# A change to a kernel

A Trainium2 kernel in Tile. Each change is traced through the code before it is run; then its result is given, and at the end why.

## The inputs

From the reference program:

~~~python
D_MODEL = 1024
BATCH = 1
SEQ = 1024
DEPTH = 1
GRID_W = 64
CTX_LEN = 256
HEAD_DIM = 64
ROPE_THETA = 10000.0
NORM_EPS = 1e-6
F32 = jnp.float32
A_HEADS = 4
A_QK = HEAD_DIM
A_V = 2 * HEAD_DIM
A_QBLOCK = 128
B_HEADS = 4
B_DK = HEAD_DIM // 2
B_DV = HEAD_DIM
B_GATE_RANK = 16
B_GATE_TAU = 16.0
B_CHUNK = 64
C_HEADS = 4
C_DH = HEAD_DIM
NA_ROWS = 8
NA_COLS = 16
A_WIDTH = A_HEADS * A_V
B_WIDTH = B_HEADS * B_DV
C_WIDTH = C_HEADS * C_DH
MIX_WIDTH = A_WIDTH + B_WIDTH + C_WIDTH
IN_SIZES = (A_HEADS * 2 * A_QK, A_HEADS * 2 * A_QK, A_WIDTH,
            B_HEADS * B_DK, B_HEADS * B_DK, B_WIDTH, B_WIDTH, 2 * B_GATE_RANK,
            C_WIDTH, C_WIDTH, C_WIDTH)
IN_WIDTH = sum(IN_SIZES)
N_GROUPS = 4
EXPERTS_PER_GROUP = 8
N_EXPERTS = N_GROUPS * EXPERTS_PER_GROUP
TOP_K = 2
EXPERT_HIDDEN = 512
MOE_BLOCK = 128
kernel_name = 'hybrid_prefix_diffusion_trunk'
_drawn_inputs = setup_inputs
def setup_inputs(seed: int = 0) -> dict:
    key = jax.random.key(seed)
    ks = jax.random.split(key, 23)
    D = D_MODEL
    def nrm(k, shape, s):
        return jax.random.normal(k, shape, F32) * s
    return {
        'x': nrm(ks[0], (BATCH, SEQ, D), 1.0),
        'c': nrm(ks[1], (BATCH, D), 1.0),
        'ctx': nrm(ks[2], (BATCH, CTX_LEN, D), 1.0),
        'c_ctx': nrm(ks[3], (D,), 1.0),
        'w_mod': nrm(ks[4], (DEPTH, D, 6 * D), 0.5 * D ** -0.5),
        'b_mod': nrm(ks[5], (DEPTH, 6 * D), 0.02),
        'norm1_g': 1.0 + nrm(ks[6], (DEPTH, D), 0.02),
        'norm2_g': 1.0 + nrm(ks[7], (DEPTH, D), 0.02),
        'w_in': nrm(ks[8], (DEPTH, D, IN_WIDTH), D ** -0.5),
        'w_out': nrm(ks[9], (DEPTH, MIX_WIDTH, D), MIX_WIDTH ** -0.5),
        'diff_lambda': nrm(ks[10], (DEPTH, 4, A_QK), 0.1),
        'diff_sub_g': 1.0 + nrm(ks[11], (DEPTH, A_V), 0.02),
        'gla_w_decay': nrm(ks[12], (DEPTH, 2, B_GATE_RANK, B_HEADS * B_DK), B_GATE_RANK ** -0.5),
        'gla_b_decay': nrm(ks[13], (DEPTH, 2, B_HEADS * B_DK), 0.1),
        'gla_norm_g': 1.0 + nrm(ks[14], (DEPTH, B_DV), 0.02),
        'na_rel_bias': nrm(ks[15], (DEPTH, C_HEADS, 2 * NA_ROWS - 1, 2 * NA_COLS - 1), 0.02),
        'w_router_group': nrm(ks[16], (DEPTH, D, N_GROUPS), D ** -0.5),
        'b_router_group': nrm(ks[17], (DEPTH, N_GROUPS), 0.01),
        'w_router_expert': nrm(ks[18], (DEPTH, D, N_EXPERTS), D ** -0.5),
        'b_router_expert': nrm(ks[19], (DEPTH, N_EXPERTS), 0.01),
        'w_expert_up': nrm(ks[20], (DEPTH, N_EXPERTS, D, 2 * EXPERT_HIDDEN), D ** -0.5),
        'w_expert_down': nrm(ks[21], (DEPTH, N_EXPERTS, EXPERT_HIDDEN, D), EXPERT_HIDDEN ** -0.5),
        'final_g': 1.0 + nrm(ks[22], (D,), 0.02),
    }
def setup_inputs(seed=0):
    import zlib
    import numpy as np
    out = dict(_drawn_inputs(seed))
    spreads = {}
    factors = {'norm1_g': 8.0,
     'norm2_g': 4.216,
     'diff_lambda': 3.938,
     'diff_sub_g': 29.65,
     'gla_w_decay': 2.784,
     'gla_b_decay': 7.327,
     'gla_norm_g': 8.0,
     'na_rel_bias': 184.585,
     'b_router_group': 21.416,
     'b_router_expert': 21.74,
     'final_g': 24.428}
    for name, (base, spread) in spreads.items():
        noise = np.random.default_rng([zlib.crc32(name.encode()), seed]).standard_normal(out[name].shape)
        drawn = base * np.exp(spread * noise) if base else spread * noise
        out[name] = jnp.asarray(drawn.astype(out[name].dtype))
    for name, factor in factors.items():
        out[name] = (out[name] * factor).astype(out[name].dtype)
    return out
~~~

## The kernel

This version passes the check below. Parts that the changes do not touch are left out, as marked.

~~~python
import numpy as np
from contextlib import ExitStack
import concourse.bass as bass
import concourse.tile as tile
from concourse import mybir
from concourse.bass import ds
F32 = mybir.dt.float32
F32R = mybir.dt.float32r
I32 = mybir.dt.int32
U32 = mybir.dt.uint32
AF = mybir.ActivationFunctionType
OP = mybir.AluOpType
AX = mybir.AxisListType
PSUM = bass.MemoryType.PSUM
DRAM = bass.MemoryType.DRAM
D = 1024
T = 1024
L = 256
TL = T + L
NT = 8
NTL = 10
EPS = 1e-6
E = 32
H = 512
CAP = 128
SP = 3
BP1, BET, BHT, BH2, BX1, BPEV = 2, 1, 1, 2, 2, 2
IH2 = 4
QENG = "avva"
ENG = "vvpvvppvapvapvvv"
W = [75.41, 40.8, 46.34, 55.14, 99.69, 109.74, 95.03]
RE = 7
RW = 34
# ... lines 34 to 39 stand in the diff
DRAIN = 30
LATE = 3
HL = 1
START = """
Lx.0.4 Lm.0 Lx.4.8 R.0 Lm.1 Lw q.3 q.2 q.1 C.0 q.0 x.0.4 w q.5 q.6 q.7 q.4 h.0.0 x.4.8 a.0.0
R.1 h.1.0 Lx.8.10 C.1 q.9 h.2.0 h.3.1 Lm.2 R.2 q.8 h.0.1 h.1.1 x.8.10 Lm.3 C.2 h.2.1 h.3.0 a.1.0 a.0.1 h.1.2
h.2.2 a.2.0 a.1.1 h.4.0 a.2.1 h.0.2 h.4.1 S.3.0 a.3.0 h.3.2 a.3.1 C.3 S.3.1 h.5.1 h.5.0 h.4.2 w a.4.1 S.3.4 h.6.1
# ... lines 47 to 53 stand in the diff
v.31 p3.6 place.4 router.5 nb.7 p2.6 norm2.6 ma.7 q1a.7 h0.6 h1.6 q0a.7 mb.7 q0b.7 table.4 q1b.7 choose.5 router.6
a0.7 h0.7 a1.7 rank.5 h1.7 norm2.7 choose.6 place.5 router.7 table.5 rank.6 place.6 H.7 choose.7 rank.7 table.6
place.7 table.7
"""
def body(nc, tc, d, tap=None, upto=None):
    tap = tap or {}
    ctx = ExitStack()
    def out_tap(name, ap):
        if name in tap:
            nc.sync.dma_start(tap[name], ap)
    def dmab(t, src):
        nc.sync.dma_start(t, src)
    G = ctx.enter_context(tc.tile_pool(name="G", bufs=1))
    DR = ctx.enter_context(tc.tile_pool(name="DR", bufs=1, space=DRAM))
    QS = DR.tile([4, 32, 8, T], F32, name="QS")
    KS = DR.tile([4, 32, 8, TL], F32, name="KS")
    VA = DR.tile([TL, 512], F32, name="VA")
    CQ = DR.tile([2, 128, T], F32, name="CQ")
    CK = DR.tile([2, 128, TL], F32, name="CK")
    VN = DR.tile([TL, 256], F32, name="VN")
    MR = DR.tile([2, 4, 512], F32, name="MR")
    H2 = DR.tile([T, D], F32, name="H2")
# ... lines 76 to 81 stand in the diff
        ri, vi = r.bitcast(I32), v.bitcast(I32)
        yield eng.tensor_scalar(ri, vi, -0.5, 1597463007.0, op0=OP.mult, op1=OP.add)
        for _ in range(3):
            yield eng.tensor_mul(t, r, r)
            if eng is nc.vector:
                yield eng.scalar_tensor_tensor(t, t, -0.5, v, op0=OP.mult, op1=OP.mult)
                yield eng.scalar_tensor_tensor(r, t, 1.5, r, op0=OP.add, op1=OP.mult)
            else:
# ... lines 90 to 94 left out
    def copy(c, o, i):
        nc.scalar.copy(o, i) if c == "a" else eng(c).tensor_copy(o, i)
    def run(g):
        for _ in g:
            pass
    def rsqrt(v, r, t, eng=nc.vector):
        run(rsqrt_steps(v, r, t, eng))
    def bcast_rows(src_row_ap, n):
        return bass.AP(tensor=src_row_ap.tensor, offset=src_row_ap.offset, ap=[[0, 128], [1, n]])
# ... lines 104 to 108 left out
    wps = [None, WP.enter_context(tc.tile_pool(name="wa", bufs=1, side="right"))]
    BQ = ExitStack()
    bq = BQ.enter_context(tc.tile_pool(name="bq", bufs=1, side="right"))
    qbT = bq.tile([128, T], F32, name="qbT")
# ... lines 113 to 117 left out
    wps[0] = HP.enter_context(tc.tile_pool(name="wb", bufs=1))
# ... lines 119 to 122 left out
    def load_w(c0, later=False):
        wp = wps[turns.pop(0)]
        wh = wp.tile([128, 8, 256], F32R, name="wh")
        wl = wp.tile([128, 8, 256], F32R, name="wl")
        def parts():
            for z in range(2):
                s = slice(4 * z, 4 * z + 4)
# ... lines 130 to 146 left out
    ps1 = P1.enter_context(tc.tile_pool(name="ps1", bufs=2, space=PSUM))
# ... lines 148 to 154 left out
    nc.scalar.activation(ce, cc, AF.Exp, scale=-1.0)
# ... lines 156 to 189 left out
        pr = ps1.tile([128, 512], F32, name="pt")
# ... lines 191 to 195 left out
    def mod_cols(i, a=None, row=None):
        pm = ps1.tile([128, 2, 2, 2], F32, name="pm", bufs=1)
        for m in range(2):
            for j in range(2):
                cs = slice(128 * j, 128 * j + 128)
# ... lines 201 to 229 left out
    def h_make(k, ci):
        t0, n = TCH[ci]
        s = 1 if ci == 2 else 0
        pt = ps1.tile([128, 512], F32, name="pt")
# ... lines 234 to 240 left out
    def qk_add(k, ci):
        t0, n = TCH[ci]
        ks = [int(x[0]) for x in pieces if int(x[1]) == ci]
# ... lines 244 to 252 left out
    rows, sums, wst = {}, {}, {}
# ... lines 254 to 286 left out
    for (c, ci), ps in pq.items():
# ... lines 288 to 316 left out
        ps = pj.tile([128, 512], F32, name="pj")
# ... lines 318 to 327 left out
        ps = pj.tile([128, 512], F32, name="pj")
# ... lines 329 to 416 left out
    def stage_a():
# ... lines 418 to 424 left out
        st["p"] = ST2.enter_context(tc.tile_pool(name="st3", bufs=2))
# ... lines 426 to 429 left out
        w, job, before = nxt, job_rb, None
# ... lines 431 to 453 left out
        live = set(range(len(gens)))
# ... lines 455 to 463 left out
    st["p"] = ST.enter_context(tc.tile_pool(name="st2", bufs=2))
    SM = ExitStack()
    mm = SM.enter_context(tc.tile_pool(name="mm", bufs=1))
    PB = ExitStack()
    pb = PB.enter_context(tc.tile_pool(name="pb", bufs=1, space=PSUM))
# ... lines 469 to 506 left out
        pt = pb.tile([128, 512], F32, name="pl", bufs=2)
        nc.tensor.transpose(pt[:32, :128], bmT, ident)
        rows = mm.tile([32, 128], F32, name="rows")
# ... lines 510 to 513 left out
    def gen_s():
        S1 = ExitStack()
        bs = S1.enter_context(tc.tile_pool(name="bs", bufs=1, side="right"))
# ... lines 517 to 549 left out
        bs = S2.enter_context(tc.tile_pool(name="bt", bufs=2, side="right"))
        grow = bs.tile([128, 256], F32, name="grow", bufs=1)
        dmab(grow, bass.AP(tensor=d["gla_g"].tensor, offset=d["gla_g"].offset, ap=[[0, 128], [0, 4], [1, 64]]))
# ... lines 553 to 593 left out
                cur = bs.tile([128, 64], F32, name="s0")
# ... lines 595 to 605 left out
        for n_, (z, (c0, c1, seq)) in enumerate(flat):
# ... lines 607 to 626 left out
    def gen_l():
# ... lines 628 to 756 left out
        def readout(g):
# ... lines 758 to 770 left out
            def turn(cg, c):
                pt = pb.tile([128, 512], F32, name="pl", bufs=2)
# ... lines 773 to 775 left out
            for c in range(GT):
                cg = g * GT + c
                o3 = oB[:, c, :].rearrange("p (a b) -> p a b", b=64)
# ... lines 779 to 791 left out
        for n_, (g, lv, hm) in enumerate(levels):
# ... lines 793 to 808 left out
    def gen_c():
# ... lines 810 to 862 left out
                s = c2.tile([128, 640], F32, name="cs", bufs=3)
# ... lines 864 to 875 left out
        def trans(hp_, w, j):
            s = prob[hp_, w][j]
            pt = pc.tile([128, 640], F32, name="cps")
# ... lines 879 to 899 left out
        for n_ in range(len(pairs) + 2):
# ... lines 901 to 916 left out
        return bass.AP(tensor=mrf.tensor, offset=mrf.offset + i * D, ap=[[0, 128], [1, D]])
# ... lines 918 to 927 left out
    def wout_early(row):
        hi = wps[1].tile([128, 8, 256], F32R, name="wh").rearrange("p (k a) f -> p k (a f)", k=2)
        lo = wps[1].tile([128, 8, 256], F32R, name="wl").rearrange("p (k a) f -> p k (a f)", k=2)
# ... lines 931 to 939 left out
    def wout(row):
        o3 = late["o3"]
        hi = o3.tile([128, 2, D], F32R, name="whh")
        lo = o3.tile([128, 2, D], F32R, name="whl")
        for k in range(2):
            raw = o3.tile([128, D], F32, name="raw", bufs=2)
            dmab(raw, d["w_out"][row + 128 * k:row + 128 * k + 128, :])
            eng(ENG[14]).tensor_mul(raw, raw, late["m2"])
            wout_part(k, hi, lo, raw)
        return hi, lo
    def gen_o(rows_of, hi, lo, last=False):
        o1, x1 = late["o1"], late["x1"]
        for t in range(NT):
            mix = rows_of(t)
            mh = o1.tile([128, 2, 128], F32R, name="mh", bufs=2)
            ml = o1.tile([128, 2, 128], F32R, name="ml", bufs=2)
            nc.scalar.copy(mh, mix)
            eng(ENG[15]).tensor_sub(ml, mix, mh.bitcast(F32))
            for n in range(2):
                cs = slice(512 * n, 512 * n + 512)
                ps = pj.tile([128, 512], F32, name="pj")
                for k in range(2):
                    nc.tensor.matmul(ps, lhsT=mh[:, k, :], rhs=hi[:, k, cs], start=(k == 0), stop=False)
                    nc.tensor.matmul(ps, lhsT=mh[:, k, :], rhs=lo[:, k, cs], start=False, stop=False)
                    nc.tensor.matmul(ps, lhsT=ml[:, k, :], rhs=hi[:, k, cs], start=False, stop=(k == 1))
                nc.vector.tensor_add(x1[:, t, cs], ps, x1[:, t, cs])
                if last and n:
                    nc.scalar.dma_start(X1[t * 128:(t + 1) * 128, :], x1[:, t, :])
# ... lines 968 to 971 left out
    A = ExitStack()
    O1 = ExitStack()
    qtl = {}
    def load_q(t, g):
        q = qtl[t, g] = late["aq"].tile([128, 2, 4, 128], F32R, name="aq")
        for z in range(2):
            src = QS[2 * z:2 * z + 2].rearrange("z i q t -> (z i) q t")[:, 4 * g:4 * g + 4, t * 128:(t + 1) * 128]
            for half in range(2):
                dmab(q[64 * half:64 * half + 64, z].bitcast(F32), src)
    def last_steps():
        ST.__exit__(None, None, None)
        HP.__exit__(None, None, None)
        late["xp"] = xp = Xp.__enter__()
        late["tabs"] = (xp.tile([128, 192], F32, name="iot"), xp.tile([128, 2, NT], F32, name="gate"),
                        xp.tile([128, NT, 9], F32, name="gmx"), xp.tile([128, 2, NT], F32, name="eid"),
# ... lines 987 to 993 stand in the diff
        late["aq"] = A.enter_context(tc.tile_pool(name="aq", bufs=2))
        late["o1"] = o1 = O1.enter_context(tc.tile_pool(name="o1", bufs=1))
        late["x1"] = x1 = O1.enter_context(tc.tile_pool(name="x1", bufs=1)).tile([128, NT, D], F32, name="x1")
        for t in range(NT):
            dmab(x1[:, t, :], d["x"][t * 128:(t + 1) * 128, :])
    def load_a():
        aps = late["aps"]
        late["kk"] = kk = [aps[i // 2].tile([128, TL], F32R, name=f"ak{i}") for i in range(8)]
# ... lines 1002 to 1017 left out
    mixC = McS.__enter__().tile([128, 2, T], F32, name="mixC")
    CS = ExitStack()
    c2 = CS.enter_context(tc.tile_pool(name="c2", bufs=2, side="right"))
    pc = CS.enter_context(tc.tile_pool(name="pc", bufs=2, space=PSUM))
    merge((main, W[5]), (gen_c(), W[6]))
    out_tap("mixB", mixB.rearrange("p t j q -> p j t q"))
    out_tap("mixC", mixC)
    CS.__exit__(None, None, None)
    O3 = ExitStack()
    late["o3"] = O3.enter_context(tc.tile_pool(name="o3", bufs=1, side="right"))
# ... lines 1028 to 1037 left out
    if upto == "o1":
        nc.sync.dma_start(d["out"], X1)
# ... lines 1040 to 1043 left out
    xp, kk, va = late["xp"], late["kk"], late["va"]
    iot, gate, gmx, eid, rk, sidx, gidx, sido, gido, bexp, novt, lg, run_, acc, g01 = late["tabs"]
    dmab(iot, d["iota"])
    cio, cio99, cgrp = iot[:, 0:128], iot[:, 128:160], iot[:, 160:192]
    V = nc.vector
    a2 = A.enter_context(tc.tile_pool(name="a2", bufs=2))
# ... lines 1050 to 1052 left out
    rws.extend(Rp.enter_context(tc.tile_pool(name=f"rw{i}", bufs=1, side="right")) for i in range(RE))
# ... lines 1054 to 1061 left out
    dmab(lamv, bass.AP(tensor=dl.tensor, offset=dl.offset, ap=[[0, 128], [64, 4], [1, 64]]))
# ... lines 1063 to 1113 left out
    def ring():
        rws.append(rws.pop(0))
        return rws[-1].tile([128, D], F32, name="wraw")
# ... lines 1117 to 1135 left out
        nc.scalar.activation(p_, u.s[m], AF.Exp, bias=u.nm[:, m:m + 1], accum_out=accu)
    def a_mix(u):
        nm, (p0, p1) = u.nm, u.p
# ... lines 1139 to 1141 left out
    def a_trans(u, c0, nn):
        if c0 == 0:
            u.eT = a2.tile([128, TL], F32, name="eT", bufs=BET)
        pt = apt()
# ... lines 1146 to 1161 left out
    class Til:
# ... lines 1163 to 1166 left out
        def small(self, name, shape, bufs=2):
            return w2.tile([128] + shape, F32, name=name, bufs=bufs)
        def norm(self, a=0, b=4):
            ss = self.ss[:, :, a:b]
            v = self.small("nv", [4])[:, :b - a]
            r = self.small("nr", [2, 4])[:, :, :b - a]
            W = self.eng
            if W is V:
                yield V.scalar_tensor_tensor(v, ss[:, 1], EPS, ss[:, 1], op0=OP.mult, op1=OP.mult)
                yield V.scalar_tensor_tensor(v, ss[:, 0], 1.0 / 128, v, op0=OP.mult, op1=OP.add)
            else:
                yield W.tensor_mul(v, ss[:, 1], ss[:, 1])
                yield W.tensor_scalar(v, v, EPS, None, op0=OP.mult)
                yield W.tensor_scalar(r[:, 1], ss[:, 0], 1.0 / 128, None, op0=OP.mult)
                yield W.tensor_add(v, v, r[:, 1])
            yield from rsqrt_steps(v, r[:, 0], r[:, 1], W)
            for h in range(a, b):
                yield W.tensor_scalar(self.oA[:, h, :], self.oA[:, h, :], r[:, 0, h - a:h - a + 1], None, op0=OP.mult)
        def mixt(self, a=0, b=4):
# ... lines 1186 to 1188 left out
            pt = apt()
# ... lines 1190 to 1195 left out
            cs = slice(128 * a, 128 * b)
            nc.scalar.activation(self.m[:, cs], pt[:, cs], AF.Copy, scale=gsub)
            nc.scalar.copy(self.mh[:, cs], self.m[:, cs])
        def low(self, a=0, b=4, eng=nc.gpsimd):
            cs = slice(128 * a, 128 * b)
            eng.tensor_sub(self.ml[:, cs], self.m[:, cs], self.mh[:, cs].bitcast(F32))
        def proj_heads(self, ps, n, k0, k1):
            cs = slice(512 * n, 512 * n + 512)
# ... lines 1204 to 1208 left out
        def add_x1(self, ps, n):
# ... lines 1210 to 1212 left out
            cs = slice(512 * n, 512 * n + 512)
# ... lines 1214 to 1216 left out
        def proj(self, n, ps=None):
            ps = apt()[:, :256] if ps is None else ps
            cs = slice(256 * n, 256 * n + 256)
# ... lines 1220 to 1224 left out
            if self.t < NT - 2:
                ev = self.small("pev", [256], BPEV)
# ... lines 1227 to 1234 left out
        def norm2(self):
            last = self.t == NT - 1
            W = V if last else nc.gpsimd
            h2, s2 = self.h2, self.s2
# ... lines 1239 to 1252 left out
        def late_h2(self):
            h2, x, r = self.h2, self.x1, self.r2[:, 0:1]
            rows = slice(self.t * 128, (self.t + 1) * 128)
# ... lines 1256 to 1264 left out
        def ht(self, g, pt=None, eng=None):
# ... lines 1266 to 1330 left out
        def table(self, pt, out=None):
# ... lines 1332 to 1356 left out
    man.enter_context(tc.manual_schedule(engines={ET.PE, ET.DVE, ET.Activation}))
    t4, t5, t6, t7 = tl[4:]
    raws = {}
    for i in range(DRAIN):
# ... lines 1361 to 1377 left out
        if 8 <= i < 8 + RE:
            early.append(rws[i - 8].tile([128, D], F32, name="wraw"))
            e_, k_ = divmod(i - 8, 8)
# ... lines 1381 to 1414 left out
        if "rank" in todo:
            t_ = todo["rank"]
# ... lines 1417 to 1420 left out
        if "router" in todo:
            t_ = todo["router"]
# ... lines 1423 to 1437 left out
    def last_step(what, n):
        t_ = tl[min(n, NT - 1)]
        if what in ("s0", "s1"):
# ... lines 1441 to 1445 left out
        elif what in ("x0", "x1"):
# ... lines 1447 to 1449 left out
        elif what in ("T0", "T4"):
# ... lines 1451 to 1471 left out
        elif what in ("p0", "p1", "p2", "p3"):
# ... lines 1473 to 1479 left out
        elif what in ("a0", "a1"):
            t_.add_x1(St[0], int(what[1]))
        elif what in ("h0", "h1"):
# ... lines 1483 to 1496 left out
        what, n = x.split(".")
# ... lines 1498 to 1511 left out
    def overflow_tables(cid):
        def bc(ap2, n):
            return ap2[:, :, None].to_broadcast([128, NT, n])
        def rt_(name, shape, dt=F32, bufs=1):
            return e1.tile([128] + shape, dt, name=name, bufs=bufs)
        ge = rt_("ge", [NT, 4])
        V.tensor_tensor(ge, lg[:, :, 0:4], bc(gmx[:, :, 0], 4), op=OP.subtract)
# ... lines 1519 to 1522 left out
        V.tensor_reduce(pg, ge, axis=AX.X, op=OP.add)
# ... lines 1524 to 1531 left out
        ds_ = rt_("ds", [NT])
        V.tensor_scalar(ds_, dd, 1.0, None, op0=OP.add)
# ... lines 1534 to 1536 left out
        V.tensor_mul(gate[:, 0, :], ds_, pg)
# ... lines 1538 to 1540 left out
        V.tensor_mul(gate[:, 1, :], ds_, pg)
        yield
        ci32 = rt_("ci32", [E], I32)
        V.tensor_scalar(ci32, run_, 127.0, None, op0=OP.add)
        yield
        V.tensor_scalar(ci32, ci32, 7, None, op0=OP.arith_shift_right)
        yield
        ob = rt_("ob", [E])
        V.tensor_copy(ob, ci32)
        yield
        V.tensor_scalar(ob, ob, -1.0, 0.0, op0=OP.add, op1=OP.max)
        yield
        oin = rt_("oin", [E])
        one_ = rt_("one_", [E])
        nc.gpsimd.memset(one_, 1.0)
        yield
        V.tensor_tensor_scan(oin, one_, ob, 0.0, op0=OP.mult, op1=OP.add)
        yield
# ... lines 1559 to 1565 stand in the diff
                        op=OP.is_le)
        yield
        bs = e1.tile([1, NOV], F32, name="bs")
        V.tensor_reduce(bs, be, axis=AX.X, op=OP.add)
        yield
        V.tensor_scalar(bs, bs, float(E - 1), None, op0=OP.min)
        yield
        V.tensor_copy(bexp, bs)
        yield
        OH = rt_("OH", [NT, E])
        col = rt_("col", [2, NT])
        for j in range(2):
            V.tensor_tensor(OH, cio99[:, None, :].to_broadcast([128, NT, E]), bc(eid[:, j, :], E), op=OP.is_equal)
            yield
            V.tensor_tensor(OH, OH, oex[:, None, :].to_broadcast([128, NT, E]), op=OP.mult)
            yield
            V.tensor_reduce(col[:, j, :], OH, axis=AX.X, op=OP.add)
            yield
        ri = rt_("ri", [2, NT], I32)
        rq = rt_("rq", [2, NT])
        sl = rt_("sl", [2, NT])
        V.tensor_copy(ri, rk)
        yield
        V.tensor_scalar(ri, ri, 7, None, op0=OP.arith_shift_right)
# ... lines 1590 to 1592 left out
        V.scalar_tensor_tensor(sl, rq, -128.0, rk, op0=OP.mult, op1=OP.add)
# ... lines 1594 to 1596 left out
        V.tensor_scalar(rq, rq, 0.0, -999.0, op0=OP.is_equal, op1=OP.mult)
# ... lines 1598 to 1600 left out
        ptab = pe.tile([128, 4, 128], F32, name="ept")
        ptf = ptab.rearrange("p a b -> p (a b)")[:, :NOV]
        hot = {}
        for n_ in range(2 * NT + 2):
            if n_ > 1:
                m_ = n_ - 2
                nc.tensor.matmul(ptf, lhsT=hot[m_][0], rhs=hot[m_][1], start=(m_ == 0), stop=(m_ == 2 * NT - 1))
            if n_ < 2 * NT:
                j, t = divmod(n_, NT)
                hot[n_] = rt_("ohr", [128], bufs=3), rt_("ohc", [NOV], bufs=3)
                V.tensor_scalar(hot[n_][0], cio, sl[:, j, t:t + 1], None, op0=OP.is_equal)
# ... lines 1612 to 1614 left out
        V.tensor_scalar(sido, ptf, 8192.0, None, op0=OP.add)
# ... lines 1616 to 1618 left out
    rws = [Ex.enter_context(tc.tile_pool(name=f"rw{i}", bufs=1)) for i in range(RE, RW)] + rws
    sp = Ex.enter_context(tc.tile_pool(name="sp", bufs=SP))
    e1 = Ex.enter_context(tc.tile_pool(name="e1", bufs=1))
    e2 = Ex.enter_context(tc.tile_pool(name="e2", bufs=2))
    pe = Ex.enter_context(tc.tile_pool(name="pe", bufs=2, space=PSUM))
    pd = Ex.enter_context(tc.tile_pool(name="pd", bufs=1, space=PSUM))
    m5 = e1.tile([128, D], F32, name="m5")
    xgs = [e1.tile([128, D], F32, name=f"xg{i}") for i in range(2)]
    gU, gU01, sU = gidx.bitcast(U32), g01.bitcast(U32), sidx.bitcast(U32)
    def e_load(src, n):
        out = []
        for kk in range(n):
            out.append(ring())
            nc.sync.dma_start(out[kk], src[:, kk, :])
        return out
    def split(raw):
        hi = sp.tile([128, D], F32R, name="whi")
        lo = sp.tile([128, D], F32R, name="wlo")
        nc.scalar.copy(hi, raw)
        nc.vector.tensor_sub(lo, raw, hi.bitcast(F32))
        return hi, lo
    def e_gather(gi_, xg):
        nc.gpsimd.indirect_dma_start(out=xg, out_offset=None, in_=H2,
                                     in_offset=bass.IndirectOffsetOnAxis(ap=gi_, axis=0),
                                     bounds_check=T - 1, oob_is_err=False)
    def x_tiles():
        return (e2.tile([128, 8, 128], F32R, name="xh", bufs=1), e2.tile([128, 8, 128], F32R, name="xl", bufs=1))
    def e_turn(src, n, h, l, g):
        pt = pe.tile([128, 4, 128], F32, name="ept")
        for i in range(4):
            nc.tensor.transpose(pt[:, i, :], src[:, (4 * g + i) * 128:(4 * g + i + 1) * 128], ident)
        gs = slice(4 * g, 4 * g + 4)
        nc.scalar.copy(h[:, gs, :], pt)
        nc.vector.tensor_sub(l[:, gs, :], pt, h[:, gs, :].bitcast(F32))
    def e_mm(ps, k, nk, w, a):
        hi, lo = w
        ah, al = a
        for n in range(2):
            cs = slice(512 * n, 512 * n + 512)
            nc.tensor.matmul(ps[:, cs], lhsT=ah[:, k, :], rhs=hi[:, cs], start=(k == 0), stop=False)
            nc.tensor.matmul(ps[:, cs], lhsT=ah[:, k, :], rhs=lo[:, cs], start=False, stop=False)
            nc.tensor.matmul(ps[:, cs], lhsT=al[:, k, :], rhs=hi[:, cs], start=False, stop=(k == nk - 1))
    def e_silu(pu):
        sg = e2.tile([128, 512], F32, name="sg", bufs=1)
        nc.scalar.activation(sg, pu[:, 0:512], AF.Sigmoid)
        nc.vector.tensor_mul(sg, sg, pu[:, 0:512])
        nc.vector.tensor_mul(sg, sg, pu[:, 512:])
        return sg
    def a_tiles():
        return (e2.tile([128, 4, 128], F32R, name="ah", bufs=1), e2.tile([128, 4, 128], F32R, name="al", bufs=1))
    def e_scatter(py, si_, last=False):
        y = e2.tile([128, D], F32, name="y", bufs=2)
        if last:
            nc.scalar.copy(y[:, 0:512], py[:, 0:512])
# ... lines 1673 to 1682 stand in the diff
        kind, e = blocks[b]
        if j < RE:
            loaded[j] = early[j]
        else:
# ... lines 1687 to 1694 stand in the diff
    xts, dgs, fgs = [], [], []
    def kept():
# ... lines 1697 to 1718 stand in the diff
        for j in range(RW):
            load_tile(j)
# ... lines 1721 to 1734 stand in the diff
        e_turn(xgs[0], 8, *xs[0], 1)
        for j in range(1, SP):
            split_next(j)
        e_gather(gU[:, 2:3], xgs[0])
        nc.scalar.dma_start(m5, mrow(3))
        cid2 = e1.tile([128, 2, NT], F32, name="cid2")
# ... lines 1741 to 1756 stand in the diff
                ps = (pe.tile([128, D], F32, name="epu"), None)[0] if kind == 0 else pd.tile([128, D], F32, name="epy")
# ... lines 1758 to 1843 stand in the diff
    ctx.close()
LAM_INIT = 0.8 - 0.6 * 1.0
_SIZES = (512, 512, 512, 128, 128, 256, 256, 32, 256, 256, 256)
_OFF = [0]
for _s in _SIZES:
    _OFF.append(_OFF[-1] + _s)
def _columns():
    o = dict(zip(("qa", "ka", "va", "qb", "kb", "vb", "rb", "gb", "qn", "kn", "vn"), _OFF))
    r = np.arange
    def rot(base):
        out = []
        for p in range(2):
            for lo in (0, 16):
                for q in range(4):
                    b = base + (4 * p + q) * 64
                    out += [b + lo + r(16), b + 32 + lo + r(16)]
# ... lines 1860 to 1864 left out
    for _, c in parts:
        offs.append(n)
        n += len(c)
    return np.concatenate([c for _, c in parts]), tuple(offs)
PERM, OFFS = _columns()
def _constants():
    f4 = np.float32
    p = np.arange(128)
    c = {"ident": np.eye(128, dtype=f4)}
    inv = np.power(f4(10000.0), -(np.arange(16, dtype=f4) / f4(16))).astype(f4)
    t = np.arange(T)
    ang = np.concatenate([(t // 64).astype(f4)[:, None] * inv, (t % 64).astype(f4)[:, None] * inv], 1).T.astype(f4)
# ... lines 1877 to 1880 left out
    for hm in (1, 2, 4, 8, 16):
        r = p[:, None] % 32
        masks.append((r // (2 * hm) == q[None] // (2 * hm)) & (r // hm != q[None] // hm))
# ... lines 1884 to 1886 left out
    for w in range(8):
# ... lines 1888 to 1890 left out
        rs, cs = np.clip(r - 4, 0, 8), np.clip(q - 8, 0, 48)
# ... lines 1892 to 1949 left out
~~~

## The check

Each version is built for the chip and then run in the instruction-level simulator with its race detector on. The run must end, and the outputs must be finite and agree with the reference within bounds. A version can fail by a data race, a semaphore race, a deadlock, NaN or inf, wrong values, a read of memory that it has not written, or a refusal by the build. The simulator fills memory that was never written with NaN and refuses most reads of bytes that still belong to an earlier tile. Tile gives a tile its slot at its first write; tiles of one tag take their slots in the order in which the code first writes them, while other ready work may be reordered; a deadlock over slots is found when the kernel is built. The race detector takes semaphore waits and drains, with what follows from them, as order. Queue order serves between TensorE's matmuls and transposes, except in the row-tile case below; on another engine it does not order a compute instruction's write after an earlier compute instruction's read, whatever the distance. It also counts as data races, when nothing orders them, two engines on one PSUM bank and 32-partition quadrant, reads included; two matmuls from different row tiles of one tiling mode into one bank and quadrant; and two Pool instructions in which different Q7 cores both read or both write the same 16 partitions, the cores being counted from each operand's start partition. A wait on an engine's compute instruction covers its earlier compute instructions. Most reads of SBUF or PSUM bytes last written under another tensor's name are refused, padding included.

## Change 1, to the kernel above

~~~diff
--- before.py
+++ after.py
@@ -34,6 +34,7 @@
 NOV = 16
 TCH = [(0, 512), (512, 512), (1024, 256)]
 NSLOT = (E + NOV) * CAP
+HOLD = 2
 def stage_names():
     return ["mod", "proj", "b", "c", "a", "out", "route", "moe"]
 LAGS = dict(norm=1, mixt=3, p0=4, p1=5, p2=6, p3=7, norm2=7, ht0=8, ht1=9, router=10, rank=12, table=14)
@@ -47,7 +48,6 @@
 S.3.2 a.4.0 h.6.0 a.5.0 h.7.0 a.4.2 a.1.2 h.7.1 a.2.2 a.6.0 a.7.0 h.6.2 h.5.2 a.6.1 h.7.2 S.3.3 S.3.6 S.3.5 a.3.2 a.7.1
 a.5.1 a.5.2 N a.7.2 a.6.2 S.3.7 a.0.2
 """
-FINAL = "p0 p1 s0 p2 s1 r01 o0 p3 s2 o1 p4 s3 r23 o2 p5 s4 o3 p6 s5 r45 u4 p7 s6 o5 r6 h7 r7 o6 o7"
 LAST = """
 s0.30 T0.28 table.3 m.29 s1.30 x1.30 T4.28 p2.5 T8.28 T0.29 x0.30 v.28 s0.31 T4.29 s1.31 m.30 x0.31 T8.29 router.4
 choose.4 p3.5 mixt.6 v.29 norm2.5 T0.30 T8.30 x1.31 m.31 T4.30 v.30 p0.6 na.7 rank.4 T0.31 T4.31 T8.31 h0.5 h1.5 p1.6
@@ -76,6 +76,7 @@
     X1 = DR.tile([T, D], F32, name="X1")
     YS = DR.tile([2 * T, D], F32, name="YS")
     TB = DR.tile([NSLOT, 1], I32, name="TB")
+    GTE = [DR.tile([T, 1], F32, name=f"GTE{i}") for i in range(HOLD)]
     ident = G.tile([128, 128], F32, name="ident")
     dmab(ident, d["ident"])
     def rsqrt_steps(v, r, t, eng):
@@ -987,7 +988,7 @@
                         xp.tile([128, 2, NT], F32, name="rk"), xp.tile([128, E], I32, name="sidx"),
                         xp.tile([128, E], I32, name="gidx"), xp.tile([128, NOV], I32, name="sido"),
                         xp.tile([128, NOV], I32, name="gido"), xp.tile([1, NOV], I32, name="bexp"),
-                        xp.tile([1, 1], I32, name="novt"), xp.tile([128, NT, 36], F32, name="lg"),
+                        xp.tile([1, 2], I32, name="novt"), xp.tile([128, NT, 36], F32, name="lg"),
                         xp.tile([128, E], F32, name="run"), xp.tile([128, E], F32, name="acc"),
                         xp.tile([128, 2], I32, name="g01"))
         late["aps"] = [A.enter_context(tc.tile_pool(name=f"ap{h}", bufs=1)) for h in range(4)]
@@ -1559,7 +1560,9 @@
         oex = rt_("oex", [E])
         V.tensor_sub(oex, oin, ob)
         yield
-        V.tensor_copy(novt, oin[0:1, E - 1:E])
+        V.tensor_copy(novt[:, 0:1], oin[0:1, E - 1:E])
+        yield
+        V.tensor_scalar(novt[:, 1:2], oin[0:1, E - 1:E], 1.0, None, op0=OP.min)
         yield
         be = e1.tile([1, NOV, E], F32, name="be")
         V.tensor_tensor(be, oin[0:1, None, :].to_broadcast([1, NOV, E]), cio[0:1, :NOV, None].to_broadcast([1, NOV, E]),
@@ -1673,10 +1676,15 @@
             nc.vector.tensor_copy(y[:, 512:], py[:, 512:])
         else:
             nc.scalar.copy(y, py)
+        return y_scatter(y, si_)
+    def y_scatter(y, si_):
         return nc.gpsimd.indirect_dma_start(out=YS, out_offset=bass.IndirectOffsetOnAxis(ap=si_, axis=0),
                                             in_=y, in_offset=None, bounds_check=2 * T - 1, oob_is_err=False)
-    blocks = [x for e in range(E) for x in ((0, e), (1, e - 1)) if x[1] >= 0] + [(1, E - 1)]
+    ME = E - HOLD
+    blocks = [x for e in range(ME) for x in ((0, e), (1, e - 1)) if x[1] >= 0] + [(1, ME - 1)]
+    blocks += [(kind, e) for kind in range(2) for e in range(ME, E)]
     stream = [(b, k) for b, (kind, e) in enumerate(blocks) for k in range((8, 4)[kind])]
+    NM = 12 * ME
     loaded, pieces, xs, sgs, acts, scat = {}, {}, {}, {}, {}, []
     def load_tile(j):
         b, k = stream[j]
@@ -1687,8 +1695,11 @@
             loaded[j] = ring()
             src = (d["w_up"], d["w_down"])[kind][e, 128 * k:128 * k + 128, :]
             (nc.gpsimd if RW - LATE <= j < RW else nc.sync).dma_start(loaded[j], src)
+        if j == len(stream) - 1:
+            for t in range(NT):
+                load_x1(t, nc.sync)
     def split_next(j):
-        if j < len(stream):
+        if j < NM:
             pieces[j] = split(loaded.pop(j))
             if j + RW < len(stream):
                 load_tile(j + RW)
@@ -1697,22 +1708,68 @@
         x2 = ring()
         rws.pop()
         return x2
-    def load_ends(e):
-        if e == E - 3:
-            fgs.append(kept())
-            nc.gpsimd.dma_start(fgs[0], bcast_rows(d["final_g"], D))
-        for t in range(4) if e == E - 3 else range(4, NT):
-            load_x1(t, nc.gpsimd)
-    def gate_diagonals():
-        for j in range(2):
-            dgs.append(kept().rearrange("p (t q) -> p t q", t=NT))
-            for t in range(NT):
-                nc.scalar.activation(dgs[j][:, t, :], ident, AF.Copy, scale=gate[:, j, t:t + 1])
-                yield
     def load_x1(t, eng):
         x2 = kept()
         eng.dma_start(x2, X1[t * 128:(t + 1) * 128, :])
         xts.append(x2)
+    def small(name, shape):
+        return e1.tile([128] + shape, F32, name=name)
+    gm = small("gm", [2, NT])
+    gs = small("gs", [HOLD])
+    Ph = []
+    def held_gates():
+        hold, few, held = small("hold", [2, NT]), small("few", [2, NT]), small("held", [HOLD, NT])
+        V.tensor_scalar(few, rk, float(CAP), None, op0=OP.is_lt)
+        yield
+        V.tensor_mul(few, few, gate)
+        yield
+        V.tensor_copy(gm, gate)
+        yield
+        nc.gpsimd.memset(gs, 0.0)
+        for i in range(HOLD):
+            V.tensor_scalar(hold, eid, float(ME + i - 99), None, op0=OP.is_equal)
+            yield
+            V.tensor_mul(hold, hold, few)
+            yield
+            V.tensor_sub(gm, gm, hold)
+            yield
+            V.tensor_add(held[:, i, :], hold[:, 0, :], hold[:, 1, :])
+            yield
+            nc.gpsimd.dma_start(GTE[i].rearrange("(t p) o -> p (t o)", p=128), held[:, i, :])
+        tk, tok = small("tk", [HOLD]), small("tok", [HOLD, NT])
+        V.tensor_copy(tk, gidx[:, ME:E])
+        yield
+        for i in range(HOLD):
+            V.tensor_scalar(tok[:, i, :], cio[:, :NT], -128.0, tk[:, i:i + 1], op0=OP.mult, op1=OP.add)
+            yield
+        for _ in range(12):
+            yield
+        for i in range(HOLD):
+            nc.gpsimd.indirect_dma_start(out=gs[:, i:i + 1], out_offset=None, in_=GTE[i],
+                                         in_offset=bass.IndirectOffsetOnAxis(ap=gU[:, ME + i:ME + i + 1], axis=0),
+                                         bounds_check=T - 1, oob_is_err=False)
+            yield
+        held_tok.append(tok)
+    def held_places():
+        for i in range(HOLD):
+            Ph.append(kept().bitcast(F32R).rearrange("p (t q) -> p t q", t=NT))
+            for t in range(NT):
+                nc.gpsimd.tensor_scalar(Ph[i][:, t, :], cio, held_tok[0][:, i, t:t + 1], None, op0=OP.is_equal)
+    held_tok = []
+    def turn32(src, n, dst, g):
+        pt = pe.tile([128, 4, 128], F32, name="ept")
+        for i in range(4):
+            nc.tensor.transpose(pt[:, i, :], src[:, (4 * g + i) * 128:(4 * g + i + 1) * 128], ident)
+        (nc.vector.tensor_copy if g else nc.scalar.copy)(dst[:, 4 * g:4 * g + 4, :], pt)
+    def mm32(ps, k, nk, w, a):
+        for n in range(2):
+            cs = slice(512 * n, 512 * n + 512)
+            nc.tensor.matmul(ps[:, cs], lhsT=a[:, k, :], rhs=w[:, cs], start=(k == 0), stop=(k == nk - 1))
+    def scatter(i_):
+        for p_ in scat:
+            tc.declare_no_dep(i_.ins, p_.ins, reason="rows of other tokens or choices")
+        scat.append(i_)
+    yts, ys_ = {}, {}
     with tc.manual_schedule(engines={ET.PE, ET.DVE, ET.Activation, ET.Pool}):
         e_gather(gU01[:, 0:1], xgs[0])
         e_gather(gU01[:, 1:2], xgs[1])
@@ -1721,14 +1778,18 @@
         extra = {}
         for b, (kind, e) in enumerate(blocks):
             j0 = stream.index((b, 0))
-            if kind == 1:
-                before = j0 - 4 if e < E - 1 else j0 - HL
+            if kind == 1 and e < ME:
+                before = j0 - 4 if e < ME - 1 else j0 - 2
                 extra.setdefault(before, []).append(("h", e, 0))
-            if kind == 0 and e:
+            if kind == 0 and 0 < e < ME:
                 prev = max(i for i in range(b) if blocks[i][0] == 0)
                 jn = stream.index((prev + 1, 0)) if prev + 1 < b else j0
                 extra.setdefault(jn + (1 if jn < j0 else 0), []).append(("x", e, 0))
                 extra.setdefault(jn + (2 if jn < j0 else 0), []).append(("x", e, 1))
+            if kind == 0 and e >= ME:
+                jn = NM - (6, 2)[e - ME]
+                extra.setdefault(jn, []).append(("x", e, 0))
+                extra.setdefault(jn + 1, []).append(("x", e, 1))
         xs[0] = x_tiles()
         split_next(0)
         e_turn(xgs[0], 8, *xs[0], 0)
@@ -1741,16 +1802,21 @@
         nc.scalar.dma_start(cid2, d["dest"])
         side_work = iter(())
         ps = None
-        for j, (b, k) in enumerate(stream):
+        for j, (b, k) in enumerate(stream[:NM]):
             kind, e = blocks[b]
             for what, e_, g in extra.get(j, ()):
                 if what == "h":
                     acts[e_] = a_tiles()
                     e_turn(sgs.pop(e_), 4, *acts[e_], 0)
                 else:
-                    if g == 0:
-                        xs[e_] = x_tiles()
-                    e_turn(xgs[e_ % 2], 8, *xs[e_], g)
+                    if e_ >= ME:
+                        if e_ == ME and g == 0:
+                            xs[ME], xs[E - 1] = (a.bitcast(F32) for a in x_tiles())
+                        turn32(xgs[e_ % 2], 8, xs[e_], g)
+                    else:
+                        if g == 0:
+                            xs[e_] = x_tiles()
+                        e_turn(xgs[e_ % 2], 8, *xs[e_], g)
                     if g == 1 and e_ + 2 < E:
                         e_gather(gU[:, e_ + 2:e_ + 3], xgs[e_ % 2])
             if k == 0:
@@ -1758,86 +1824,162 @@
             e_mm(ps, k, (8, 4)[kind], pieces.pop(j), xs[e] if kind == 0 else acts[e])
             if (b, k) == (8, 0):
                 side_work = overflow_tables(cid2)
+            if (b, k) == (30, 0):
+                side_work = held_gates()
             next(side_work, None)
             if kind == 0 and k == 7:
                 sgs[e] = e_silu(ps)
             split_next(j + SP)
             if kind == 1 and k == 3:
-                i_ = e_scatter(ps, sU[:, e:e + 1], e == E - 1)
-                for p_ in scat:
-                    tc.declare_no_dep(i_.ins, p_.ins, reason="rows of other tokens or choices")
-                scat.append(i_)
-                if e in (E - 3, E - 2):
-                    load_ends(e)
-                if e == E - 3:
-                    side_work = gate_diagonals()
+                scatter(e_scatter(ps, sU[:, e:e + 1], e == ME - 1))
+                if e == ME - 6:
+                    z_ = ring()
+                    nc.gpsimd.memset(z_, 0.0)
+                    for e_ in range(ME, E):
+                        scatter(y_scatter(z_, sU[:, e_:e_ + 1]))
         for _ in side_work:
             pass
-    fg = fgs[0]
-    nov = nc.values_load(novt[0:1, 0:1], min_val=0, max_val=NOV)
-    with tc.For_i(0, nov, 1) as i:
-        ev = nc.values_load(bexp[0:1, ds(i, 1)], engines=[mybir.EngineType.SP], min_val=0, max_val=E - 1)
-        gcol = e2.tile([128, 1], I32, name="gcol")
-        scol = e2.tile([128, 1], I32, name="scol")
-        nc.vector.tensor_copy(gcol, gido[:, ds(i, 1)])
-        nc.vector.tensor_copy(scol, sido[:, ds(i, 1)])
-        e_gather(gcol.bitcast(U32), xgs[0])
-        x, act = x_tiles(), a_tiles()
-        for g in range(2):
-            e_turn(xgs[0], 8, *x, g)
-        pu = pe.tile([128, D], F32, name="epu")
-        for k, w in enumerate(e_load(d["w_up"][ds(ev, 1)].rearrange("o (k p) f -> p (o k) f", p=128), 8)):
-            e_mm(pu, k, 8, split(w), x)
-        e_turn(e_silu(pu), 4, *act, 0)
-        py = pd.tile([128, D], F32, name="epy")
-        for k, w in enumerate(e_load(d["w_down"][ds(ev, 1)].rearrange("o (k p) f -> p (o k) f", p=128), 4)):
-            e_mm(py, k, 4, split(w), act)
-        e_scatter(py, scol.bitcast(U32))
-    if upto == "out":
-        for n_, t_ in (("gate", gate), ("sidx", sidx), ("gidx", gidx), ("sido", sido), ("gido", gido), ("novt", novt), ("bexp", bexp)):
-            out_tap(n_, t_)
-    yts = []
-    for t in range(NT):
-        yts.append((ring(), ring()))
-        for j in range(2):
-            dmab(yts[t][j], YS[j * T + t * 128:j * T + (t + 1) * 128, :])
-    s3 = e2.tile([128, NT], F32, name="s3", bufs=1)
-    r3 = e2.tile([128, 2, NT], F32, name="r3", bufs=1)
-    sh = e2.tile([128, 2], F32, name="sh", bufs=1)
-    pss = {}
-    def f_step(what, ts):
-        t = ts[0]
-        xt, y0, y1 = xts[t], *yts[t]
-        a, b = ts[0], ts[-1] + 1
-        if what == "p":
-            ps = pss[t] = pe.tile([128, D], F32, name="epu")
+        s3 = small("s3", [NT])
+        r3 = small("r3", [2, NT])
+        for t in range(NT):
+            yts[t] = [ring(), ring()]
+            for j in range(2):
+                dmab(yts[t][j], YS[j * T + t * 128:j * T + (t + 1) * 128, :])
+            if t == 2:
+                held_places()
+        ygs = [kept() for _ in range(HOLD)]
+        fgs.append(kept())
+        dmab(fgs[0], bcast_rows(d["final_g"], D))
+        fg = fgs[0]
+        pu, pys, a32, hl_ = {}, {}, {}, {}
+        def pre(t):
+            y0, y1 = yts[t]
+            nc.scalar.activation(y0, y0, AF.Copy, scale=gm[:, 0, t:t + 1])
+            V.scalar_tensor_tensor(y0, y1, gm[:, 1, t:t + 1], y0, op0=OP.mult, op1=OP.add)
+            V.tensor_mul(y0, y0, m5)
+            V.tensor_add(xts[t], xts[t], y0)
+        def up(e, ks):
+            if ks[0] == 0:
+                pu[e] = pe.tile([128, D], F32, name="epu")
+            for k in ks:
+                mm32(pu[e], k, 8, loaded.pop(NM + 8 * (e - ME) + k), xs[e])
+        def hidden(e):
+            sgs[e] = e_silu(pu[e])
+        def turn_hidden(e):
+            if e == ME:
+                a32[ME], a32[E - 1] = (a.bitcast(F32) for a in a_tiles())
+            turn32(sgs[e], 4, a32[e], 0)
+        def down(e):
+            pys[e] = (pd.tile([128, D], F32, name="epy"), pe.tile([128, D], F32, name="epu"))[0] if e == ME else \
+                pe.tile([128, D], F32, name="epu")
+            for k in range(4):
+                mm32(pys[e], k, 4, loaded.pop(NM + 8 * HOLD + 4 * (e - ME) + k), a32[e])
+        def result(e):
+            i, py = e - ME, pys[e]
+            yg = ygs[i]
+            hi, lo = sp.tile([128, D], F32R, name="whi"), sp.tile([128, D], F32R, name="wlo")
+            hl_[e] = hi, lo
             for n in range(2):
                 cs = slice(512 * n, 512 * n + 512)
-                for j, y in enumerate((y0, y1)):
-                    nc.tensor.matmul(ps[:, cs], lhsT=dgs[j][:, t, :], rhs=y[:, cs], start=(j == 0), stop=(j == 1))
-        elif what == "s":
-            nc.vector.tensor_mul(y0, pss[t], m5)
-            nc.vector.tensor_add(xt, xt, y0)
-            nc.scalar.activation(y0, xt, AF.Square, accum_out=s3[:, t:t + 1])
-        elif what == "h":
+                V.scalar_tensor_tensor(yg[:, cs], py[:, cs], gs[:, i:i + 1], m5[:, cs], op0=OP.mult, op1=OP.mult)
+                nc.scalar.copy(hi[:, cs], yg[:, cs])
+                V.tensor_sub(lo[:, cs], yg[:, cs], hi[:, cs].bitcast(F32))
+            ys_[e] = e2.tile([128, D], F32, name="y", bufs=2)
+            nc.scalar.copy(ys_[e], py)
+        pss = {}
+        def place_held(n_, t):
+            ps = pss[t] = (pd.tile([128, D], F32, name="epy"), None)[0] if n_ % 3 == 2 else pe.tile([128, D], F32, name="epu")
             for n in range(2):
                 cs = slice(512 * n, 512 * n + 512)
-                nc.vector.tensor_mul(y0[:, cs], pss[t][:, cs], m5[:, cs])
-                nc.vector.tensor_add(xt[:, cs], xt[:, cs], y0[:, cs])
-                nc.scalar.activation(y0[:, cs], xt[:, cs], AF.Square, accum_out=sh[:, n:n + 1])
-            nc.vector.tensor_add(s3[:, t:t + 1], sh[:, 0:1], sh[:, 1:2])
-        elif what == "r":
-            nc.vector.tensor_scalar(s3[:, a:b], s3[:, a:b], 1.0 / D, EPS, op0=OP.mult, op1=OP.add)
-            rsqrt(s3[:, a:b], r3[:, 0, a:b], r3[:, 1, a:b])
-        elif what == "o":
-            nc.vector.scalar_tensor_tensor(xt, xt, r3[:, 0, t:t + 1], fg, op0=OP.mult, op1=OP.mult)
-        elif what == "u":
-            nc.scalar.activation(xt, xt, AF.Copy, scale=r3[:, 0, t:t + 1])
-            nc.gpsimd.tensor_mul(xt, xt, fg)
-        if what in "ou":
+                for m, (e, z) in enumerate((e, z) for e in range(ME, E) for z in range(2)):
+                    nc.tensor.matmul(ps[:, cs], lhsT=Ph[e - ME][:, t, :], rhs=hl_[e][z][:, cs], start=(m == 0),
+                                     stop=(m == 2 * HOLD - 1))
+        def add_held(t):
+            V.tensor_add(xts[t], pss[t], xts[t])
+            nc.scalar.activation(yts[t][0], xts[t], AF.Square, accum_out=s3[:, t:t + 1])
+        def norm(a, b, eng_):
+            v = s3[:, a:b]
+            eng_.tensor_scalar(v, v, 1.0 / D, EPS, op0=OP.mult, op1=OP.add)
+            rsqrt(v, r3[:, 0, a:b], r3[:, 1, a:b], eng_)
+        def store(t):
+            V.scalar_tensor_tensor(xts[t], xts[t], r3[:, 0, t:t + 1], fg, op0=OP.mult, op1=OP.mult)
+            nc.sync.dma_start(d["out"][t * 128:(t + 1) * 128, :], xts[t])
+        up(ME, range(8))
+        pre(0)
+        hidden(ME)
+        up(E - 1, range(2))
+        turn_hidden(ME)
+        up(E - 1, range(2, 8))
+        pre(1)
+        pre(2)
+        pre(3)
+        hidden(E - 1)
+        down(ME)
+        turn_hidden(E - 1)
+        pre(4)
+        result(ME)
+        down(E - 1)
+        pre(5)
+        pre(6)
+        pre(7)
+        result(E - 1)
+        for n_, t in enumerate(range(NT)):
+            place_held(n_, t)
+        for t in (0, 1, 2):
+            add_held(t)
+        norm(0, 2, nc.gpsimd)
+        add_held(3)
+        norm(2, 4, nc.gpsimd)
+        add_held(4)
+        store(0)
+        store(1)
+        add_held(5)
+        norm(4, 6, nc.gpsimd)
+        store(2)
+        store(3)
+        add_held(6)
+        add_held(7)
+        store(4)
+        store(5)
+        norm(6, 8, V)
+        store(6)
+        store(7)
+    again = nc.values_load(novt[0:1, 1:2], min_val=0, max_val=1)
+    with tc.For_i(0, again, 1):
+        for e in range(ME, E):
+            y_scatter(ys_[e], sU[:, e:e + 1])
+        nov = nc.values_load(novt[0:1, 0:1], min_val=0, max_val=NOV)
+        with tc.For_i(0, nov, 1) as i:
+            ev = nc.values_load(bexp[0:1, ds(i, 1)], engines=[mybir.EngineType.SP], min_val=0, max_val=E - 1)
+            gcol = e2.tile([128, 1], I32, name="gcol")
+            scol = e2.tile([128, 1], I32, name="scol")
+            nc.vector.tensor_copy(gcol, gido[:, ds(i, 1)])
+            nc.vector.tensor_copy(scol, sido[:, ds(i, 1)])
+            e_gather(gcol.bitcast(U32), xgs[0])
+            x, act = x_tiles(), a_tiles()
+            for g in range(2):
+                e_turn(xgs[0], 8, *x, g)
+            pu_ = pe.tile([128, D], F32, name="epu")
+            for k, w in enumerate(e_load(d["w_up"][ds(ev, 1)].rearrange("o (k p) f -> p (o k) f", p=128), 8)):
+                e_mm(pu_, k, 8, split(w), x)
+            e_turn(e_silu(pu_), 4, *act, 0)
+            py = pd.tile([128, D], F32, name="epy")
+            for k, w in enumerate(e_load(d["w_down"][ds(ev, 1)].rearrange("o (k p) f -> p (o k) f", p=128), 4)):
+                e_mm(py, k, 4, split(w), act)
+            e_scatter(py, scol.bitcast(U32))
+        for t in range(NT):
+            xt, y0, y1 = ring(), ring(), ring()
+            dmab(xt, X1[t * 128:(t + 1) * 128, :])
+            for j, y in enumerate((y0, y1)):
+                dmab(y, YS[j * T + t * 128:j * T + (t + 1) * 128, :])
+            V.tensor_scalar(y0, y0, gate[:, 0, t:t + 1], None, op0=OP.mult)
+            V.scalar_tensor_tensor(y0, y1, gate[:, 1, t:t + 1], y0, op0=OP.mult, op1=OP.add)
+            V.tensor_mul(y0, y0, m5)
+            V.tensor_add(xt, xt, y0)
+            nc.scalar.activation(y0, xt, AF.Square, accum_out=s3[:, t:t + 1])
+            norm(t, t + 1, V)
+            V.scalar_tensor_tensor(xt, xt, r3[:, 0, t:t + 1], fg, op0=OP.mult, op1=OP.mult)
             nc.sync.dma_start(d["out"][t * 128:(t + 1) * 128, :], xt)
-    for w in FINAL.split():
-        f_step(w[0], [int(x) for x in w[1:]])
     Ex.__exit__(None, None, None)
     Rp.__exit__(None, None, None)
     Xp.__exit__(None, None, None)
~~~

### Trace

1. Hunks in order.
- `HOLD = 2`; `FINAL` removed.
- DRAM columns `GTE0`, `GTE1` [1024, 1].
- `novt` [1, 1] becomes [1, 2]; column 1 gets min(total, 1).
- `y_scatter` is split out of `e_scatter`.
- `blocks`: experts 30 and 31 move to the end, ups first, then downs; `NM = 12 * ME`.
- `load_tile` loads all x1 rows after the last weight; `split_next` stops at `NM`.
- `held_gates`, `held_places`, `turn32`, `mm32` and `scatter` arrive; Pool joins the manual schedule.
- `extra`: the hidden turn of the last split expert moves to `j0 - 2`; x turns of 30 and 31 go to `NM - 6` and `NM - 2`.
- Main loop over `stream[:NM]`, with zero rows scattered at `ME - 6`.
- Held experts, placement matmuls, norm and stores; then a conditional loop redoing the result.

2. Stream numbers. `ME` = 30, `NM` = 360. Up of expert e starts at 8e + 4(e-1), so up 29 is j = 344..351. Down 28 follows at 352..355 and down 29 at 356..359. Held tiles are 360..367 (up 30), 368..375 (up 31), 376..379 and 380..383 (downs). The total is 384, which agrees with 32 * 12.

3. Ring slots. `z_ = ring()` comes at the end of down 24, j = 307, after `split_next(310)` loaded tile 344. It takes the slot of tile 311, whose split is issued in the next trip. Does Pool's memset then block its own releaser? The split of 311 is on ACT and DVE and needs sp slots freed by PE, with nothing from Pool's later queue. It closes; afterwards tile n replaces n-33 and 378 replaces `z_`. Tile 383 replaces 349, just split at that point.

4. Kept slots. x1 takes the slots of 350..357; the ring is left with 358..383. yts 0..2 take 358..363, `Ph` 364 and 365, yts 3..7 366..375, `ygs` 376 and 377, `fg` 378. `pre(1)` to `pre(3)` need tiles up to 367 read, and `up(ME, range(8))` stands before them. `pre(4)` to `pre(7)` need 368..375, read by `up(E - 1, ...)`, also earlier. `result(ME)` writes 376's slot after `down(ME)` read it. No cycle here.

5. The turn schedule near the end of the main loop. For block (1, 29), j0 = 356, and `before = j0 - 4 if e < ME - 1 else j0 - 2` gives 354. For expert 30, `jn = NM - (6, 2)[e - ME]` also gives 354, with the second half at 355. Block (1, 29) precedes (0, 30) in `blocks`, so `extra[354]` is h 29, then x 30 g 0; `extra[355]` is x 30 g 1. The `for what, e_, g in extra.get(j, ())` loop runs ahead of `e_mm` of the same j. PE's written order is therefore: transposes h29, transposes x30g0, mm 354, transposes x30g1, mm 355.

6. Which slots do these want? `pe` has `bufs=2`, so tag `ept` has two slots; with `epu` two by two banks and `epy` two banks the 8 banks are full. h29 takes one `ept`, x30g0 the other. The transposes of x30g1 need a third, so one of the first two must be released.

7. When is h29's `ept` released? `e_turn` reads it with `nc.scalar.copy(h[:, gs, :], pt)` and the DVE sub. The destination is `acts[29] = a_tiles()`, tags `ah` and `al`, `bufs=1`. That slot belongs to `acts[28]`, which `e_mm(ps, k, (8, 4)[kind], pieces.pop(j), ... acts[e])` reads through k = 3, that is j = 355. The first write of `acts[29]` thus waits for mm 355.

8. Can x30g0's `ept` come free instead? `turn32` with g = 0 uses `nc.scalar.copy`. It stands behind h29's copy on ACT, whose order is held by `manual_schedule(engines={ET.PE, ET.DVE, ET.Activation, ET.Pool})`, and the Trainium skill's PSUM page calls ScalarE's queue strict FIFO. So neither slot is freed before h29's copy.

9. The cycle: transposes x30g1 (PE) wait for an `ept` slot; both need h29's copy on ACT; that copy needs `ah`, released by mm 355; mm 355 stands after transposes x30g1 in PE's order. No tile content or timing breaks it. The TensorE page lets only LDWEIGHTS be pulled ahead; MATMULs, transposes among them, keep program order.

10. Did the old code have this shape? There the last hidden turn was at `j0 - HL`, HL = 1, also before the last matmul of the preceding down, but only that one `ept` was in use and no further turn stood before the matmul. For middle experts `j0 - 4` lies in up e+1, after down e-1 has ended, so `ah` is free on PE's order. The new x turns at 354 and 355 are what fill both slots.

11. Remaining places. `xs[ME]` and `xs[E - 1]` reuse `xh` and `xl` after up 29 ends at 351, before 354: free. Gathers for 30 and 31 are issued in the turns of 28 and 29. `held_gates` starts at (30, 0) after the overflow tables; its DRAM write and gather pass through Tile tiles, so a dependency is tracked. `gs` is memset before its gather. fp32 matmuls in `mm32` take two fp32 operands; `Ph` is written as F32R by Pool from SBUF operands. `place_held` alternates `epu`, `epu`, `epy`, with `add_held` following on DVE in the same order: drains in turn.

12. Forecast: the slot cycle around j = 354 and 355 is fixed by written order and is found while the kernel is built, ahead of any run-time fault. The one assumption is that the manual schedule keeps PE and ACT in code order, as its name and engine set indicate. A deadlock is expected.

Verdict before the run: it deadlocks (chance of passing: 7 in 100).

### Result

The version deadlocked.

~~~text
DeadlockException: Deadlock detected!
Tile ah_15262 (needed by I-15269, InstTensorCopy from kernel.py::1654) is waiting for a slot of tag 'ah' (without tag= or offset=, a tile's tag is its name) of pool 'e2' (bufs=1); all of that tag's slots are held by ah_15188.
Tile ept_15289 (needed by I-15290, InstMatmult from kernel.py::1762) is waiting for a slot of tag 'ept' (without tag= or offset=, a tile's tag is its name) of pool 'pe' (bufs=2); all of that tag's slots are held by ept_15264, ept_15273.
Tile wraw_15176 (needed by I-15177, InstDMACopy from kernel.py::1713) is waiting for a slot of tag 'wraw' (without tag= or offset=, a tile's tag is its name) of pool 'rw18' (bufs=1); all of that tag's slots are held by wraw_14770.
Tile wraw_15411 (needed by I-15412, InstDMACopy from kernel.py::65) is waiting for a slot of tag 'wraw' (without tag= or offset=, a tile's tag is its name) of pool 'rw5' (bufs=1); all of that tag's slots are held by wraw_15084.
If the tiles on a line above must be live at the same time, raise bufs= for their tag or give some of them another tag.
  line 2088, in kernel: with tile.TileContext(nc) as tc:
~~~

## Trying a fix

Steps 5 to 9 found it: `ah_15262` is `acts[29]` behind `acts[28]`'s slot, `ept_15289` the third turn at 355. The `rw18` and `rw5` lines (tiles 357 and 378) follow from it. Restoring `j0 - HL` leaves only h29's `ept` held before matmul 355.

~~~diff
--- before.py
+++ after.py
@@ -1780,5 +1780,5 @@
             j0 = stream.index((b, 0))
             if kind == 1 and e < ME:
-                before = j0 - 4 if e < ME - 1 else j0 - 2
+                before = j0 - 4 if e < ME - 1 else j0 - HL
                 extra.setdefault(before, []).append(("h", e, 0))
             if kind == 0 and 0 < e < ME:
~~~

The x30g0 turn now comes at 354, and its ACT copy precedes h29's, so it frees one `ept` slot. At 355 h29 holds the other, x30g1 takes the freed one, and matmul 355 can release `ah`. No space is added. Main doubt: the first fault may hide one in the nested loops, where `ys_` holds both `y` slots while `e_scatter` wants another. Chance of passing: 66 in 100.

The patched version deadlocked.

~~~text
DeadlockException: Deadlock detected!
Tile wraw_16121 (needed by I-16124, InstDMACopy from kernel.py::65) is waiting for a slot of tag 'wraw' (without tag= or offset=, a tile's tag is its name) of pool 'rw28' (bufs=1); all of that tag's slots are held by wraw_15953.
Tile y_15948 (needed by I-15744, BassTileLoopBlock from kernel.py::1952) is waiting for a slot of tag 'y' (without tag= or offset=, a tile's tag is its name) of pool 'e2' (bufs=2); all of that tag's slots are held by y_15507, y_15538.
If the tiles on a line above must be live at the same time, raise bufs= for their tag or give some of them another tag.
  line 2088, in kernel: with tile.TileContext(nc) as tc:
~~~

### A second try, on top of the first

The first cycle is gone: no `ah` or `ept` line is left, and a second one that it hid now shows. `y_15507` and `y_15538` are `ys_[30]` and `ys_[31]`. `y_scatter` reads both in the outer loop, so they stay live until it ends, while `y_15948`, the tile of `e_scatter` inside the inner loop block `I-15744`, needs the same two-slot tag. The change made them outlive the main segment. The `rw28` line follows: 34 ring pools less 13 kept leave 21, the inner loop takes 12 from `rw6`, so `rw28` is xt at t = 0 (`wraw_15953`), wanted again by the 22nd tile, xt at t = 7. The two results need storage outside `y`. A third `y` slot would need 4 KiB a partition, its room unknown; `kept()` uses the slots of tiles 379 and 380.

~~~diff
--- before.py
+++ after.py
@@ -1885,5 +1885,5 @@
                 nc.scalar.copy(hi[:, cs], yg[:, cs])
                 V.tensor_sub(lo[:, cs], yg[:, cs], hi[:, cs].bitcast(F32))
-            ys_[e] = e2.tile([128, D], F32, name="y", bufs=2)
+            ys_[e] = kept()
             nc.scalar.copy(ys_[e], py)
         pss = {}
~~~

`down(ME)` reads 379 before `result(ME)` writes it, and `down(E - 1)` reads 380 before `result(E - 1)` does, so neither slot closes a cycle. Both `y` slots are free for `e_scatter`, and no space is added. The ring keeps 19 pools: enough for 12 weights, and the redo's 20th tile waits only for t = 0. The doubt is a race or wrong values in code that has not run yet. Chance of passing: 68 in 100.

The patched version passed the check.

Neither deadlock returned; nothing ran on a chip. The first run tested `j0 - HL` alone, but `ys_[e] = kept()` was never run alone. Both cure real cycles, at the cost of two ring pools in the redo. "leaves only h29's `ept` held before matmul 355" is false: x30g1 holds the other, its DVE copy queued behind h29's sub; no third is wanted. No result shows whether the redo loops were entered.

## Why change 1 failed

Two slot rules decide the case. A tile waits for its tag's slot to be released, as the messages state, so on engines kept in written order the releasing matmul may not stand behind a turn whose own slot can come free only after that matmul. Before the change, no further turn stood between the last hidden turn and that matmul.

The second rule concerns loops. A tile written before a loop and read in its body must outlive every pass, so its slot is not free for a tile inside a nested loop, even where the read stands earlier in the body. The message for `y` agrees with that. Before the change, the overflow loop read no `y` tile written outside it, so `e_scatter` had both slots.

On a chip. The build stops while the instructions are being ordered, so no program exists and nothing reaches a chip.

The trace in hindsight. The forecast of a deadlock was right, and steps 5 to 9 decided it. One clause of step 1 is false: Pool does not join the manual schedule with this change, since the line with `ET.Pool` is unchanged context in the diff; the forecast does not rest on it. Step 10 is loose at its end: hidden 29 and the x30 turn at 354 fill both `ept` slots, and the turn at 355 is the one that lacks a third. Step 12 rested on the assumption that `manual_schedule` keeps PE and ACT in code order; the result agrees with it. Step 11 looked at the remaining places but never counted the `y` slots across the two nested loops, where the second deadlock lay. Its claims about gates and placement were not tested by the build failures; the patched version passed with those lines unchanged.

To carry over. When turns are moved to new trips in a manually ordered stream, count the PSUM tiles of one tag open before the matmul that releases each turn's single-buffered destination; if a turn that stands before that matmul needs a slot which can come free only after it, the build deadlocks. A slot that another engine frees earlier in its own order may be used again. When a loop reads tiles written before it, count each as held throughout against its own tag, wherever that tag is used inside it.
